# A change to a kernel

A Trainium2 kernel in Tile. Each change is traced through the code before it is run; then its result is given, and at the end why.

## The inputs

From the reference program:

~~~python
D_MODEL = 1024
BATCH = 1
SEQ = 2048
DEPTH = 2
HEAD_DIM = 64
GRID_W = 64
NQ_A = 4
NKV_A = 2
NQ_B = 4
NKV_B = 2
NH_C = 4
NQ_D = 4
NKV_D = 2
DIFF_DIM = HEAD_DIM // 2
BRANCH_W = 4 * HEAD_DIM
D_MIX = 4 * BRANCH_W
D_IN = (2 * NQ_A + 2 * NKV_A) * HEAD_DIM + (2 * NQ_B + 2 * NKV_B) * HEAD_DIM + 4 * NH_C * HEAD_DIM + (2 * NQ_D + 2 * NKV_D) * 2 * DIFF_DIM
Q_BLOCK = 128
WINDOW = 128
NA_KH = 8
NA_KW = 16
ROPE_THETA = 10000.0
EPS = 1e-6
NEG_INF = -1e30
kernel_name = "hybrid_parallel_heads_encoder"
_drawn_inputs = setup_inputs
def setup_inputs(seed: int = 0) -> dict:
    key = jax.random.key(seed)
    ks = jax.random.split(key, 14)
    f32 = jnp.float32
    nrm = lambda k, shp: jax.random.normal(k, shp, dtype=f32)
    return {
        "x": nrm(ks[0], (BATCH, SEQ, D_MODEL)),
        "norm_g": 1.0 + 0.02 * nrm(ks[1], (DEPTH, D_MODEL)),
        "w_in": nrm(ks[2], (DEPTH, D_MODEL, D_IN)) * D_MODEL ** -0.5,
        "w_out": nrm(ks[3], (DEPTH, D_MIX, D_MODEL)) * D_MIX ** -0.5,
        "qn_a": 1.0 + 0.02 * nrm(ks[4], (DEPTH, HEAD_DIM)),
        "kn_a": 1.0 + 0.02 * nrm(ks[5], (DEPTH, HEAD_DIM)),
        "sink_b": 0.5 * nrm(ks[6], (DEPTH, NQ_B)),
        "rpb_c": 0.1 * nrm(ks[7], (DEPTH, NH_C, 2 * NA_KH - 1, 2 * NA_KW - 1)),
        "lam_q1": 0.1 * nrm(ks[8], (DEPTH, DIFF_DIM)),
        "lam_k1": 0.1 * nrm(ks[9], (DEPTH, DIFF_DIM)),
        "lam_q2": 0.1 * nrm(ks[10], (DEPTH, DIFF_DIM)),
        "lam_k2": 0.1 * nrm(ks[11], (DEPTH, DIFF_DIM)),
        "subln_d": 1.0 + 0.02 * nrm(ks[12], (DEPTH, 2 * DIFF_DIM)),
        "final_g": 1.0 + 0.02 * nrm(ks[13], (D_MODEL,)),
    }
def setup_inputs(seed=0):
    import zlib
    import numpy as np
    out = dict(_drawn_inputs(seed))
    spreads = {}
    factors = {'norm_g': 4.137,
     'qn_a': 8.0,
     'kn_a': 8.0,
     'sink_b': 8.0,
     'rpb_c': 8.0,
     'lam_k1': 4.473,
     'subln_d': 8.0,
     'final_g': 2.742}
    for name, (base, spread) in spreads.items():
        noise = np.random.default_rng([zlib.crc32(name.encode()), seed]).standard_normal(out[name].shape)
        drawn = base * np.exp(spread * noise) if base else spread * noise
        out[name] = __import__('jax').numpy.asarray(drawn.astype(out[name].dtype))
    for name, factor in factors.items():
        out[name] = (out[name] * factor).astype(out[name].dtype)
    return out
~~~

## The kernel

This version passes the check below. Parts that the changes do not touch are left out, as marked.

~~~python
import math
from itertools import cycle
from contextlib import ExitStack
import numpy as np
import concourse.bass as bass
import concourse.tile as tile
from concourse import mybir
from concourse._compat import with_exitstack
from concourse.masks import make_identity
F32 = mybir.dt.float32
F32R = mybir.dt.float32r
ACTF = mybir.ActivationFunctionType
ALU = mybir.AluOpType
AX = mybir.AxisListType
PSUM = bass.MemoryType.PSUM
DRAM = bass.MemoryType.DRAM
S = 2048
D = 1024
DEPTH = 2
NT = S // 128
KD = D // 128
HALF = NT // 2
EPS = 1e-6
# ... lines 24 to 38 stand in the diff
OFF_A, OFF_B, OFF_C, OFF_D = 0, 768, 1536, 2560
def c_window(rg):
    if rg == 0:
        return 0, 9
# ... lines 43 to 45 left out
def rope_table():
    t = np.arange(S)
# ... lines 48 to 54 left out
    cc, sc = cs(t % 64, 32)
    cb, sb = cs(t, 64)
    cd, sd = cs(t, 32)
    return np.ascontiguousarray(np.concatenate([cr, cc, sr, sc, cb, sb, cd, sd], 1).astype(np.float32))
# ... lines 59 to 63 left out
def trunk_kernel(ctx, tc, x, norm_g, w_in, w_out, qn_a, kn_a, sink_b, rpb_c, lam_q1, lam_k1, lam_q2, lam_k2,
                 subln_d, final_g, rope, bmask, out, depth=DEPTH):
    nc = tc.nc
    V, A, G, PE = nc.vector, nc.scalar, nc.gpsimd, nc.tensor
    const = ctx.enter_context(tc.tile_pool(name="const", bufs=1, reuse_waits="tile"))
    lay = ctx.enter_context(tc.tile_pool(name="lay", bufs=1, reuse_waits="tile"))
    big = ctx.enter_context(tc.tile_pool(name="big", bufs=10, reuse_waits="tile"))
    big2 = ctx.enter_context(tc.tile_pool(name="big2", bufs=2, reuse_waits="tile"))
    dr = ctx.enter_context(tc.tile_pool(name="dr", bufs=1, space=DRAM))
    idr = const.tile([128, 128], F32R, name="idr")
    with tc.tile_pool(name="idp", bufs=1) as idp:
# ... lines 75 to 78 left out
    def transpose_raw(dst, src):
        PE.transpose(dst.bitcast(F32R), src, idr)
# ... lines 81 to 92 left out
    def rsqrt(pool, ss, n, inv, nm):
        me = pool.tile([128, n], F32, tag=nm + "me", name=nm + "me")
        V.tensor_scalar(me, ss, inv, EPS, op0=ALU.mult, op1=ALU.add)
        rs = pool.tile([128, n], F32, tag=nm + "rs", name=nm + "rs")
# ... lines 97 to 99 left out
    def build_rep(l, buf):
# ... lines 101 to 107 left out
        for c0, c1 in ((8, 32), (32, 57)):
            x0 = 32 - 8 * (c0 // 32) - c0 % 32
            r0 = rint[:, x0:x0 + 40]
            src = bass.AP(tensor=r0.tensor, offset=r0.offset, ap=[list(r0.ap[0]), [-1, c1 - c0], [1, 40]])
# ... lines 112 to 159 left out
    def out_proj(l, mx_d, mid=None):
        last = l == depth - 1
        with tc.tile_pool(name="ost", bufs=2, reuse_waits="tile") as ost, tc.tile_pool(name="xp", bufs=2, reuse_waits="tile") as xp, \
                tc.tile_pool(name="os", bufs=4, reuse_waits="tile") as osm, tc.tile_pool(name="ms", bufs=2, reuse_waits="tile") as msp, \
                tc.tile_pool(name="yps", bufs=4, space=PSUM, reuse_waits="tile") as yps:
# ... lines 165 to 215 left out
    wo_tiles, ms_first = [], []
# ... lines 217 to 228 left out
    for l in range(depth):
# ... lines 230 to 261 left out
        ks_d = {(g, b): dr.tile([128, 4, 256 if g == "C" else 128], F32, name=f"ks{g}{l}_{b}") for g in "ABC" for b in range(4)}
# ... lines 263 to 268 left out
        def load_w(wp, st, k, c0, w, act=False, s=None, wt=None):
            if s is None:
                s = st.tile([128, w], F32, tag="st", name="wst")
# ... lines 272 to 311 left out
        dv = dvx.enter_context(tc.tile_pool(name="dv", bufs=2, reuse_waits="tile"))
        with tc.tile_pool(name="wd", bufs=16, reuse_waits="tile") as wp, tc.tile_pool(name="st", bufs=3, reuse_waits="tile") as st:
# ... lines 314 to 325 left out
            p1 = ExitStack()
            xtp = p1.enter_context(tc.tile_pool(name="xt", bufs=2, reuse_waits="tile"))
            xh = p1.enter_context(tc.tile_pool(name="xh", bufs=2, reuse_waits="tile"))
            zp = p1.enter_context(tc.tile_pool(name="zd", bufs=2, reuse_waits="tile"))
            zps = p1.enter_context(tc.tile_pool(name="zps", bufs=4, space=PSUM, reuse_waits="tile"))
            tps = p1.enter_context(tc.tile_pool(name="tps", bufs=4, space=PSUM, reuse_waits="tile"))
            vd = big.tile([128, NT, 128], F32, tag="b", name="vd")
            for c in range(2):
                kd0.append(big2.tile([128, S], F32R, tag="b", name="kd0"))
# ... lines 335 to 349 left out
            def d_post(t, z1, z2):
                rs = rstd[l][:, t:t + 1]
                zq = zp.tile([128, 384], F32, tag="zq", name="zq")
                A.activation(zq, z1, ACTF.Copy, scale=rs)
                zg = zp.tile([128, 256], F32, tag="zg", name="zg")
                V.tensor_scalar(vd[:, t, :], z2[:, 0:128], rs, 0.0, op0=ALU.mult, op1=ALU.add)
                A.activation(zg, z2[:, 128:384], ACTF.Copy, scale=rs)
                gs = zp.tile([128, 2, 128], F32, tag="gs", name="gs")
                gate(zp, zg, gs.rearrange("p a b -> p (a b)"))
# ... lines 359 to 361 left out
                cos, sin = load_rope(zp, t, 256, 32)
                r1, r2 = rope_parts(zp, zq.rearrange("p (h w) -> p h w", h=12), 12, 32, 1, cos, sin)
                qk = zp.tile([128, 12, 32], F32, tag="qk", name="qk")
                G.tensor_tensor(qk, r1, r2, op=ALU.add)
                sp = zp.tile([128, 4, 4, 32], F32R, tag="sp", name="sp")
# ... lines 367 to 371 left out
            def d_stack(t, qk, sp):
                ts = slice(t * 128, (t + 1) * 128)
                p = tps.tile([128, 512], F32, tag="t", name="qT")
                for i in range(2):
                    PE.transpose(p[:, i * 128:(i + 1) * 128], qk[:, 4 * i:4 * i + 4, :].rearrange("p a b -> p (a b)"), idn)
                qt = zp.tile([128, 2, 2, 128], F32R, tag="qt", name="qt")
# ... lines 378 to 383 left out
                p = tps.tile([128, 512], F32, tag="t", name="kT")
# ... lines 385 to 388 left out
                k1 = zp.tile([128, 256], F32R, tag="k1", name="k1")
# ... lines 390 to 393 left out
            for t in range(NT):
                h = hs.pop(t)
                if t == WPT:
                    wb = big.tile([128, 4, 2, 256], F32R, tag="b", name="wb")
                    for k in range(4):
                        s = st.tile([128, 384], F32, tag="st", name="wst")
                        wpre.append(load_w(wp, st, k, OFF_A, 256, True, s[:, 0:256], wb[:, k]))
# ... lines 401 to 403 left out
                for c in range(2):
                    z = zps.tile([128, 384], F32, tag="z", name="z")
                    for k in range(KD):
                        for _ in in_proj_k(z, h, ws[c][k], k):
                            pass
                    zs.append(z)
                cur = d_post(t, *zs)
                if prev is not None:
# ... lines 412 to 414 left out
            p1.close()
        with tc.tile_pool(name="sm", bufs=6, reuse_waits="tile") as sm, \
                tc.tile_pool(name="ov", bufs=2, reuse_waits="tile") as ov, tc.tile_pool(name="pp", bufs=2, reuse_waits="tile") as pp, \
# ... lines 418 to 429 stand in the diff
            rr_a = lay.tile([128, NT, 4], F32, tag="rr_a", name="rr_a")
            nrr_a = lay.tile([128, NT, 4], F32, tag="nrr_a", name="nrr_a")
            def tick():
# ... lines 433 to 437 left out
            def flush():
                while later:
                    later.pop(0)[1]()
            def dense_scores(q_list, k_ap, scale, nscale, zacc, p):
                mx = sm.tile([128, 4], F32, tag="mx", name="mx")
                for j in range(4):
                    s = sps.tile([128, 512], F32, tag="s", name="S")
                    c = j * 512
                    for i, q in enumerate(q_list):
                        PE.matmul(s, lhsT=q, rhs=k_ap[:, c:c + 512], start=(i == 0), stop=(i == len(q_list) - 1))
                    V.tensor_scalar(p[:, c:c + 512], s, 1.0, None, op0=ALU.mult, op1=ALU.max, accum_out=mx[:, j:j + 1])
                    tick()
                    if j < 3:
                        yield
                nm = sm.tile([128, 1], F32, tag="nm", name="nm")
                jk = sm.tile([128, 4], F32, tag="jk", name="jk")
                V.tensor_scalar(jk, mx, nscale, None, op0=ALU.mult, op1=ALU.min, accum_out=nm)
                A.activation(p, p, ACTF.Exp, bias=nm, scale=scale, accum_out=zacc)
            def dense_front(u, i):
                p, c = u["p"], slice(i * 256, (i + 1) * 256)
                tp = next(tpool).tile([128, 512], F32, tag="t", name="PTp")
                for h in range(2):
# ... lines 460 to 466 stand in the diff
                    a = j % 2
                    PE.matmul(u["o"][a * 64:(a + 1) * 64, 0:256], lhsT=u["v"](0, j), rhs=u["p"][:, :, j * 128:(j + 1) * 128],
                              start=(n < 2), stop=(n >= NT - 2))
            def small_front(u, i):
# ... lines 471 to 483 stand in the diff
                    for h in range(2):
                        PE.matmul(u["o"][h * 64:(h + 1) * 64, u["oc"]:u["oc"] + 128], lhsT=u["v"](h, j),
                                  rhs=u["pt"][0:kw, (j * 2 + h) * 128:(j * 2 + h + 1) * 128], start=(j == 0), stop=(j == n - 1))
# ... lines 487 to 490 left out
            def finish2(gg, os, t, fb, o, fp=None, cm=None):
                tp = o if fp is None else fp()[:, 0:128]
                PE.transpose(tp, gg.rearrange("p a b -> p (a b)"), idn)
                if cm is None:
                    m = ov.tile([128, 128], F32, tag="m", name="mix")
                    V.tensor_tensor(m, tp, os, op=ALU.mult)
                    nc.sync.dma_start(out=mx_d[t][:, fb, :], in_=m)
                else:
                    rg, ch = divmod(t, 2)
                    if ch == 0:
                        cm[fb] = cm["pool"].tile([128, 4, 2, 32], F32, tag=f"mc{fb}", name="mixc")
                    m = cm[fb]
                    V.tensor_tensor(m[:, :, ch, :], tp.rearrange("p (r c) -> p r c", r=4), os.rearrange("p (r c) -> p r c", r=4), op=ALU.mult)
                    if ch == 1:
                        for k in range(2):
                            nc.sync.dma_start(out=mx_d[2 * rg + k][:, fb, :], in_=m[:, 2 * k:2 * k + 2, :, :].rearrange("p r x c -> p (r x c)"))
            def take_o(u):
                os = ov.tile([128, 128], F32, tag="os", name="os", bufs=4)
                o = u["o"]
                if u["par"]:
# ... lines 511 to 514 left out
                else:
                    A.copy(os, o[:, u["oc"]:u["oc"] + 128])
                return os
            def fin_plain(u):
                os = take_o(u)
                gg = finish(u["g"], u["rz"])
                for _ in range(u["fd"]):
                    yield
                finish2(gg, os, u["t"], u["fb"], u["o"][:, 256 + u["oc"]:384 + u["oc"]], None, u.get("cm"))
            def fin_d(u):
# ... lines 525 to 532 stand in the diff
                s2 = sm.tile([128, 2], F32, tag="s2", name="s2")
                V.tensor_tensor(s2, tp[:, 0:2], rz2, op=ALU.mult)
                V.tensor_tensor(s2, s2, rz2, op=ALU.mult)
# ... lines 536 to 544 stand in the diff
                V.reciprocal(rz, zt)
                V.tensor_scalar(rz, rz, 0.5, 0.0, op0=ALU.mult, op1=ALU.add)
                return rz
            def load_gate(g, t, i):
                gt = ov.tile([128, 128], F32, tag="gt", name="gt", bufs=7)
                if g == "C":
                    rg, ch = divmod(t, 2)
                    src = bass.AP(tensor=gc_d.tensor, offset=gc_d.offset + (256 * rg + 32 * ch) * 256 + i * 128,
                                  ap=[[16384, 4], [256, 32], [1, 128]])
                    nc.sync.dma_start(out=gt, in_=src)
                else:
                    nc.sync.dma_start(out=gt, in_=(gd_d[t] if g == "D" else gs_d[g, t])[:, i, :])
                return gt
# ... lines 558 to 565 stand in the diff
                for g in groups:
                    ends.append((ends[-1] if ends else 0) + sum(u["ns"] for u in g))
                def s_all():
                    for g in groups:
                        for u in g:
                            for _ in u["s"](u):
                                cnt[0] += 1
                                yield
                sg = s_all()
                fa = 0.0
                def fillers(n):
                    nonlocal fa
# ... lines 578 to 580 left out
                    adv(fill, k)
# ... lines 582 to 585 left out
                def slot(target):
                    fin_all()
                    n = max(0, math.ceil(target - 1e-6) - cnt[0])
                    for _ in range(n):
                        next(sg, None)
                        fillers(f_rate / n)
                    if n == 0:
                        fillers(f_rate)
                while cnt[0] < ends[0]:
                    next(sg)
# ... lines 596 to 601 stand in the diff
                    while cnt[0] < ends[k]:
                        next(sg)
                    flush()
# ... lines 605 to 613 stand in the diff
                    flush()
                    for u in g:
                        u["get_o"](u)
                    for u in g:
                        u["back"](u)
                    for u in g:
                        fins.append(u["fin"](u))
                while fins:
                    fin_all()
                    fillers(f_rate)
            def own_o(u):
                u["o"] = ops.tile([128, 512], F32, tag="o", name="O")
            def d_scores(u):
                kv, t = u["kv"], u["t"]
                q = u["qp"].tile([128, 4, 128], F32R, tag="qd", name="qd")
                for c in range(2):
                    nc.sync.dma_start(out=q[c * 64:(c + 1) * 64, :, :].bitcast(F32).rearrange("p m q -> p (m q)"),
                                      in_=qd_d[t][kv].rearrange("a d m q -> (a d) (m q)"))
                u["g"] = load_gate("D", t, kv)
                u["p"] = pp.tile([128, 2, S], F32, tag="p", name="P")
                u["rz"] = sm.tile([128, 2], F32, tag="rz2", name="rz2")
                for g in range(2):
                    zt = sm.tile([128, 2], F32, tag="zt", name="zt")
                    p1 = u["p1"].tile([128, S], F32, tag="p1", name="P1")
                    for c in range(2):
                        yield from dense_scores([q[:, g * 2 + c, :]], u["k"](c), SC32, -SC32, zt[:, c:c + 1], p1 if c else u["p"][:, g, :])
                        if c == 0:
                            yield
                    def comb(p0=u["p"][:, g, :], p1=p1, zt=zt, g=g):
                        rz = sm.tile([128, 2], F32, tag="rz", name="rz")
                        V.reciprocal(rz, zt)
                        V.tensor_copy(u["rz"][:, g:g + 1], rz[:, 0:1])
                        cf = sm.tile([128, 1], F32, tag="cf", name="cf")
                        V.scalar_tensor_tensor(cf, zt[:, 0:1], nlam, rz[:, 1:2], op0=ALU.mult, op1=ALU.mult)
# ... lines 648 to 655 stand in the diff
                    ss = sm.tile([128, H], F32, tag="ss6", name="ss6")
                    V.tensor_reduce(ss, sq, axis=AX.X, op=ALU.add)
                    return rsqrt(sm, ss, H, 1.0 / 64, "a")
                def rope_ab(grp, t, z3):
                    if grp == "A":
                        cos, sin = load_rope(zp, t, 0, 64)
                        return rope_parts(zp, z3, z3.shape[1], 64, 2, cos, sin)
                    cos, sin = load_rope(zp, t, 128, 64)
                    return rope_parts(zp, z3, z3.shape[1], 64, 1, cos, sin)
                def q_chunk(grp, t, z):
                    rs = rstd[l][:, t:t + 1]
                    zq = zp.tile([128, 256], F32, tag="zq", name="zq")
# ... lines 668 to 674 left out
                    qs = zp.tile([128, 4, 64], F32, tag="qs", name="qs", bufs=3)
# ... lines 676 to 678 left out
                def q_store(grp, t, qs):
                    p = zps.tile([128, 256], F32, tag="z", name="qT")
                    for i in range(2):
                        PE.transpose(p[:, i * 128:(i + 1) * 128], qs[:, i * 128:(i + 1) * 128], idn)
                    qt = zp.tile([128, 2, 2, 128], F32R, tag="qt", name="qt")
# ... lines 684 to 689 left out
                def kv_chunk(grp, t, z):
                    rs = rstd[l][:, t:t + 1]
                    zq = zp.tile([128, 256], F32, tag="zq", name="zkv")
                    A.activation(zq, z, ACTF.Copy, scale=rs)
                    nc.sync.dma_start(out=vs_d[grp][:, t, :], in_=zq[:, 128:256])
                    ks = zp.tile([128, 2, 64], F32, tag="ks", name="ks")
# ... lines 696 to 703 left out
                def g_chunk(grp, t, z):
                    rs = rstd[l][:, t:t + 1]
                    zg = zp.tile([128, 256], F32, tag="zq", name="zg")
                    A.activation(zg, z, ACTF.Copy, scale=rs)
                    gs = zp.tile([128, 2, 128], F32, tag="gs", name="gs")
                    gate(zp, zg, gs.rearrange("p a b -> p (a b)"))
                    nc.sync.dma_start(out=gc_d[t * 128:(t + 1) * 128, :].rearrange("p (a b) -> p a b", a=2) if grp == "C" else gs_d[grp, t],
                                      in_=gs)
                def cq_chunk(grp, t, z):
                    rs = rstd[l][:, t:t + 1]
                    qs = zp.tile([128, 4, 64], F32, tag="qs", name="qs", bufs=3)
# ... lines 715 to 717 left out
                def qc_store(t, qs):
                    p = zps.tile([128, 256], F32, tag="z", name="qT")
                    for i in range(2):
                        PE.transpose(p[:, i * 128:(i + 1) * 128], qs[:, i * 128:(i + 1) * 128], idn)
                    if t % 2 == 0:
                        qcp[0] = zp.tile([128, 2, 2, 2, 4, 32], F32R, tag="qc", name="qc", bufs=1)
                    r0 = (t % 2) * 2
                    qt = qcp[0]
                    for x in range(2):
                        px = p.rearrange("p (k r x c) -> p x k r c", k=2, r=2, x=2)[:, x]
# ... lines 728 to 738 left out
                def cv_chunk(grp, t, z):
                    zv = zp.tile([128, 256], F32, tag="zq", name="zv")
# ... lines 741 to 745 left out
                for g, off in (("A", OFF_A), ("B", OFF_B)):
                    ab += [(g, off, q_chunk), (g, off + 256, kv_chunk), (g, off + 512, g_chunk)]
                cc = [("C", OFF_C, cq_chunk), ("C", OFF_C + 256, ck_chunk), ("C", OFF_C + 512, cv_chunk), ("C", OFF_C + 768, g_chunk)]
                order = [ab[0], cc[1], ab[1], cc[2], ab[3], cc[0], ab[4], ab[2], ab[5], cc[3]]
                plan = [(c, range(h * HALF, h * HALF + HALF)) for h in range(2) for c in order]
                pend_all = []
                def build_ka0():
                    k0 = big.tile([128, S], F32R, tag="b", name="kA0")
                    kt["A"] = [k0]
                    for b in range(8):
                        kl = zp.tile([128, 2, 64], F32R, tag="kl", name="kl0")
                        nc.sync.dma_start(out=kl.bitcast(F32), in_=ks_d["A", b // 2][:, (b % 2) * 2:(b % 2) * 2 + 2, 0:64])
                        yield
                        p = zps.tile([128, 256], F32, tag="z", name="kT0")
# ... lines 760 to 764 left out
                        yield
                side = build_ka0()
                def filler():
# ... lines 768 to 772 left out
                    pend = pend_all
# ... lines 774 to 776 left out
                    wcur = wpre + [load_w(wp, st, k, plan[0][0][1], 256) for k in range(len(wpre), KD)]
                    for i, ((grp, c0, post), tiles) in enumerate(plan):
                        nxt = plan[i + 1] if i + 1 < len(plan) else None
                        wnext = []
                        if i == 6:
                            build_rep(l, zp.tile([128, 256], F32, tag="qs", name="rbuf", bufs=3))
                        for n, t in enumerate(tiles):
                            lastt = n == len(tiles) - 1
                            if t not in resident:
                                h = big.tile([128, 2, D], F32R, tag="b", name="ht2")
# ... lines 787 to 789 left out
                            z = zps.tile([128, 256], F32, tag="z", name="z")
                            for k in range(KD):
                                for _ in in_proj_k(z, h, wcur[k], k):
                                    yield
                                if k == KQ and len(pend) > 1:
                                    pend.pop(0)()
                                if k == 2 and i >= KA0:
                                    next(side, None)
                                if lastt and nxt and len(wnext) < KD:
                                    wnext.append(load_w(wp, st, len(wnext), nxt[0][1], 256))
                                yield
                            pend.append(post(grp, t, z) or (lambda: None))
                            if nxt and t not in nxt[1]:
                                resident.pop(t)
                                m = nxt[1][n] if len(nxt[1]) == len(tiles) else None
                                if m is not None and m not in resident:
                                    h = big.tile([128, 2, D], F32R, tag="b", name="ht2")
                                    nc.sync.dma_start(out=h.bitcast(F32), in_=ht_d[l, m])
                                    resident[m] = h
                            progress[0] += 1
# ... lines 810 to 816 stand in the diff
                            if (kv, c) not in kds:
                                k_ = big2.tile([128, S], F32R, tag="b", name="kdt")
                                nc.sync.dma_start(out=k_.bitcast(F32), in_=kd_d[0][:, c, :])
# ... lines 820 to 839 stand in the diff
                vt[g] = v
            def load_vc(rg):
                w0, nr = c_window(rg)
                v = big.tile([128, 2, 4, 256], F32, tag="b", name="vc")
# ... lines 844 to 846 left out
            def k_load(ql, g, b):
                kls = []
                for pr in range(2 if g == "C" else 1):
                    kl = ql.tile([128, 4, 128], F32R, tag="kl", name="kl")
                    nc.sync.dma_start(out=kl.bitcast(F32), in_=ks_d[g, b][:, :, pr * 128:(pr + 1) * 128])
                    kls.append((pr, kl))
                return kls
            def k_build(g, b, kls):
                c = slice(b * 512, (b + 1) * 512)
                for pr, kl in kls:
                    p = tps.tile([128, 512], F32, tag="t", name="kT")
                    for i in range(4):
                        transpose_raw(p[:, i * 128:(i + 1) * 128], kl[:, i, :])
                    if g != "A":
                        k0 = kt[g][2 * pr]
                        A.copy(k0[0:64, c], p[0:64, :])
                        V.tensor_tensor(k0[64:128, c], p[0:64, :], k0[0:64, c].bitcast(F32), op=ALU.subtract)
                    k1 = kt[g][2 * pr + 1]
                    A.copy(k1[64:128, c], p[64:128, :])
                    V.tensor_tensor(k1[0:64, c], p[64:128, :], k1[64:128, c].bitcast(F32), op=ALU.subtract)
            def q_batch(qst, g, t, h0, n):
                x = "A" if g == "A" else "X"
                q = qst.tile([128, n * 256], F32R, tag="q" + x, name="q", bufs=3 if g == "A" else 2)
                for hh in range(2):
                    nc.sync.dma_start(out=q[hh * 64:(hh + 1) * 64, :].bitcast(F32),
                                      in_=qc_d[t // 2][:, t % 2].rearrange("d h k a q -> d (h k a q)") if g == "C" else
                                      qs_d[g, t][:, h0:h0 + n].rearrange("d m a q -> d (m a q)"))
                if g == "C":
                    qv = q.rearrange("p (h k a q) -> p h k a q", h=2, k=2, a=2)
                    return [[qv[:, m % 2, m // 2, a, :] for m in range(4)] for a in range(2)]
                qv = q.rearrange("p (m a q) -> p m a q", a=2, q=128)
                return [[qv[:, m, a, :] for m in range(n)] for a in range(2)]
            def a_scores(u):
                kv, t = u["kv"], u["t"]
                u["pre"]()
                qh, qlo = u["q"]()
                u["g"] = load_gate("A", t, kv)
                zt = sm.tile([128, 2], F32, tag="zt", name="zt")
                u["p"] = pp.tile([128, 2, S], F32, tag="p", name="P")
                for g in range(2):
                    yield from dense_scores([qh[g], qlo[g]], kt["A"][kv], rr_a[:, t, kv * 2 + g:kv * 2 + g + 1],
                                            nrr_a[:, t, kv * 2 + g:kv * 2 + g + 1], zt[:, g:g + 1], u["p"][:, g, :])
                    if g == 0:
                        yield
                u["rz"] = half_recip(zt)
                yield
            def b_scores(u):
                kv, t = u["kv"], u["t"]
                qh, qlo = u["q"]()
                u["g"] = load_gate("B", t, kv)
                j0, j1 = max(t - 1, 0), min(t + 2, NT)
# ... lines 898 to 904 stand in the diff
                    PE.matmul(s[:, 0:n], lhsT=qh[h], rhs=kt["B"][kv][:, j0 * 128:j1 * 128], start=True, stop=False)
                    PE.matmul(s[:, 0:n], lhsT=qlo[h], rhs=kt["B"][kv][:, j0 * 128:j1 * 128], start=False, stop=True)
                    V.tensor_tensor_reduce(out=p[:, g, 0:n], in0=s[:, 0:n], in1=bm[:, mo:mo + n], scale=1.0, scalar=-3e38,
                                           op0=ALU.add, op1=ALU.max, accum_out=mx[:, g:g + 1])
                    if g == 0:
                        yield
                nm = sm.tile([128, 2], F32, tag="nm2", name="nm2")
                V.scalar_tensor_tensor(nm, mx, -SC64, nsnk[:, kv * 2:kv * 2 + 2], op0=ALU.mult, op1=ALU.min)
                es = sm.tile([128, 2], F32, tag="es", name="es")
                V.tensor_tensor(es, snk[:, kv * 2:kv * 2 + 2], nm, op=ALU.add)
                A.activation(es, es, ACTF.Exp)
                zt = sm.tile([128, 2], F32, tag="ztb", name="ztb")
                for g in range(2):
                    A.activation(p[:, g, 0:n], p[:, g, 0:n], ACTF.Exp, bias=nm[:, g:g + 1], scale=SC64, accum_out=zt[:, g:g + 1])
# ... lines 919 to 922 left out
                u["v"] = lambda h, j: vt["B"][:, j0 + j, kv * 64:(kv + 1) * 64]
                yield
            def c_scores(u):
                pr, t = u["kv"], u["t"]
                rg, ch = divmod(t, 2)
                u["pre"]()
                qh, qlo = u["q"]()
                u["g"] = load_gate("C", t, pr)
                w0, nr = c_window(rg)
# ... lines 932 to 938 stand in the diff
                    s = sps.tile([128, 512], F32, tag="s", name="Sc")
                    for i, qq in enumerate((qh, qlo)):
                        PE.matmul(s[:, 0:n].rearrange("p (r c) -> p r c", c=40), lhsT=qq[h], rhs=kc, start=(i == 0), stop=(i == 1))
                    V.tensor_tensor_reduce(out=p[:, g, 0:n], in0=s[:, 0:n], in1=bias[:, h, :], scale=1.0, scalar=-3e38,
                                           op0=ALU.add, op1=ALU.max, accum_out=mx[:, g:g + 1])
                    if g == 0:
                        yield
                nm = sm.tile([128, 2], F32, tag="nm2", name="nm2")
                V.tensor_scalar(nm, mx, -SC64, 0.0, op0=ALU.mult, op1=ALU.add)
                zt = sm.tile([128, 2], F32, tag="ztb", name="ztb")
                for g in range(2):
                    A.activation(p[:, g, 0:n], p[:, g, 0:n], ACTF.Exp, bias=nm[:, g:g + 1], scale=SC64, accum_out=zt[:, g:g + 1])
                u["rz"] = half_recip(zt)
                u["ws"] = [p[:, g, :] for g in range(2)]
                u["n"], u["kw"] = nr // 3, 120
# ... lines 954 to 985 stand in the diff
                        builds.extend((g, b, [e]) for e in kls)
                    if t < NT:
                        g = "BC"[ps]
                        nk = None
                        if ps == 0 and t % 4 == 2 and t < 14:
                            nk = "B", t // 4 + 1
# ... lines 992 to 1007 stand in the diff
                            load_bias(l, edge[3], 7, 1)
                        if ps == 1 and t == 2:
                            bint[0] = big2.tile([128, 4, 512], F32, tag="b", name="bint0")[:, :, 0:480]
                            load_bias(l, bint[0], 3, 0)
                        if ps == 0 and t == 8:
                            edge[1] = bint[1][:, :, 0:360]
# ... lines 1014 to 1022 stand in the diff
                    rg, ch = divmod(t, 2)
                    if ch == 0 and pr == 0:
                        cc_["v"] = load_vc(rg)
# ... lines 1026 to 1054 stand in the diff
_INS = ['x', 'norm_g', 'w_in', 'w_out', 'qn_a', 'kn_a', 'sink_b', 'rpb_c', 'lam_q1', 'lam_k1', 'lam_q2', 'lam_k2',
        'subln_d', 'final_g', 'rope', 'bmask']
_OUTS = [((1, 2048, 1024), 'float32')]
def constants():
    return {"rope": rope_table(), "bmask": b_mask()}
def kernel(**inputs):
# ... lines 1061 to 1063 left out
    from concourse import mybir as _mybir
    from concourse.bass_utils import run_bass_kernel_spmd as _run
    inputs = dict(inputs, **constants())
    nc = _bacc.Bacc("TRN2", target_bir_lowering=False, num_devices=1)
    arrays, args = {}, []
    for name in _INS:
        a = _np.ascontiguousarray(inputs[name])
        arrays[f"in_{name}_dram"] = a
        args.append(nc.dram_tensor(f"in_{name}_dram", a.shape, _mybir.dt.from_np(a.dtype), kind="ExternalInput").ap())
    for i, (shape, dtype) in enumerate(_OUTS):
        dt = _mybir.dt.from_np(_np.dtype(dtype))
        args.append(nc.dram_tensor(f"out_{i}_dram", shape, dt, kind="ExternalOutput").ap())
# ... lines 1076 to 1080 left out
~~~

## The check

Each version is built for the chip and then run in the instruction-level simulator with its race detector on. The run must end, and the outputs must be finite and agree with the reference within bounds. A version can fail by a data race, a semaphore race, a deadlock, NaN or inf, wrong values, a read of memory that it has not written, or a refusal by the build. The simulator fills memory that was never written with NaN and refuses most reads of bytes that still belong to an earlier tile. Tile gives a tile its slot at its first write; tiles of one tag take their slots in the order in which the code first writes them, while other ready work may be reordered; a deadlock over slots is found when the kernel is built.

## Change 1, to the kernel above

~~~diff
--- before.py
+++ after.py
@@ -24,15 +24,11 @@
 GAP2 = 2
 GAP3 = 0
 KQ = 5
-EVB = 3
-EVC = 3
 MS0 = 2
 WPT = 13
 WOU = 360
 KA0 = 16
 FR2 = 12.2
-EV3 = 3
-EVA1 = 3
 SC64 = 64.0 ** -0.5
 SC32 = 32.0 ** -0.5
 NEG = -1e30
@@ -418,12 +414,10 @@
                 tc.tile_pool(name="sps", bufs=3, space=PSUM, reuse_waits="tile") as sps, tc.tile_pool(name="ops", bufs=1, space=PSUM, reuse_waits="tile") as ops, \
                 tc.tile_pool(name="tps2", bufs=2, space=PSUM, reuse_waits="tile") as tps:
             later = []
-            ev = [0]
             vt, kt = {}, {}
             tpool = cycle([tps])
-            def evac(dst, src, mode):
-                ev[0] += 1
-                if mode and ev[0] % mode == 0:
+            def evac(dst, src, on_v):
+                if on_v:
                     V.tensor_copy(dst, src)
                 else:
                     A.copy(dst, src)
@@ -460,7 +454,7 @@
                     for a in range(2):
                         j = i * 2 + a
                         PE.transpose(tp[:, (h * 2 + a) * 128:(h * 2 + a + 1) * 128], p[:, h, j * 128:(j + 1) * 128], idn)
-                evac(p[:, :, c], tp.rearrange("p (h k) -> p h k", h=2), u["ev"])
+                evac(p[:, :, c], tp.rearrange("p (h k) -> p h k", h=2), i in u["ev"])
             def dense_back(u):
                 js = range(NT) if u["fixed"] else range(NT - 1, -1, -1)
                 for n, j in enumerate(js):
@@ -471,13 +465,13 @@
                 ws, n, kw = u["ws"], u["n"], u.get("kw", 128)
                 js = [j for j in (2 * i, 2 * i + 1) if j < n]
                 if i == 0:
-                    u["pt"] = u["ptp"].tile([128, 1024], F32, tag="pt", name="PT")
+                    u["pt"] = X["pt"].tile([128, 1024], F32, tag="pt", name="PT")
                 tp = next(tpool).tile([128, 512], F32, tag="t", name="PTp")
                 for a, j in enumerate(js):
                     for h in range(2):
                         PE.transpose(tp[0:kw, (a * 2 + h) * 128:(a * 2 + h + 1) * 128], ws[h][:, j * kw:(j + 1) * kw], idn)
                 w = len(js) * 256
-                evac(u["pt"][0:kw, i * 512:i * 512 + w], tp[0:kw, 0:w], u["ev"])
+                evac(u["pt"][0:kw, i * 512:i * 512 + w], tp[0:kw, 0:w], i in u["ev"])
             def small_back(u):
                 n, kw = u["n"], u.get("kw", 128)
                 for j in range(n):
@@ -525,8 +519,8 @@
                 os = take_o(u)
                 sq = ov.tile([128, 128], F32, tag="sq", name="sq")
                 A.activation(sq, os, ACTF.Square)
-                yield
-                yield
+                for _ in range(u.get("f1", 2)):
+                    yield
                 tp = u["fp"]()
                 PE.matmul(tp[:, 0:2], lhsT=sq, rhs=bones, start=True, stop=True)
                 rz2 = u["rz"]
@@ -536,9 +530,8 @@
                 rr = rsqrt(sm, s2, 2, 1.0 / 64, "d")
                 V.tensor_tensor(rr, rr, rz2, op=ALU.mult)
                 gg = finish(u["g"], rr)
-                yield
-                yield
-                yield
+                for _ in range(u.get("f2", 3)):
+                    yield
                 finish2(gg, os, u["t"], u["fb"], u["o"], u["fp"])
             def half_recip(zt):
                 rz = sm.tile([128, 2], F32, tag="rzh", name="rzh")
@@ -558,8 +551,9 @@
             def adv(g, n):
                 for _ in range(n):
                     next(g, None)
-            def drive(groups, gap, fill, f_rate, extra=None):
+            def drive(groups, fill, f_rate, extra):
                 fins = []
+                k3 = len(units_d)
                 cnt = [0]
                 step = [0]
                 ends = []
@@ -596,6 +590,7 @@
                     fillers(f_rate / 2)
                 for k, g in enumerate(groups):
                     nf = sum(u["nv"] for u in g)
+                    gap = g[0].get("gap", 0)
                     more = ends[k + 1] - ends[k] if k + 1 < len(groups) else 0
                     for i in range(gap):
                         slot(ends[k] + more * (i + 1) / (nf + gap))
@@ -605,9 +600,10 @@
                     i = 0
                     for u in g:
                         for f in range(u["nv"]):
-                            if extra:
+                            if k >= k3 - 1:
                                 extra(step[0])
-                            step[0] += 1
+                            if k >= k3:
+                                step[0] += 1
                             u["front"](u, f)
                             i += 1
                             slot(ends[k] + more * (gap + i) / (nf + gap))
@@ -648,8 +644,12 @@
                         V.scalar_tensor_tensor(p0, p1, cf, p0, op0=ALU.mult, op1=ALU.add)
                     later.append([2, comb])
                     yield
-            with tc.tile_pool(name="st2", bufs=5, reuse_waits="tile") as st, tc.tile_pool(name="w2", bufs=10, reuse_waits="tile") as wp, \
-                    tc.tile_pool(name="z2", bufs=2, reuse_waits="tile") as zp, tc.tile_pool(name="zps2", bufs=2, space=PSUM, reuse_waits="tile") as zps:
+            if True:
+                ph2 = ExitStack()
+                st = ph2.enter_context(tc.tile_pool(name="st2", bufs=5, reuse_waits="tile"))
+                wp = ph2.enter_context(tc.tile_pool(name="w2", bufs=10, reuse_waits="tile"))
+                zp = ph2.enter_context(tc.tile_pool(name="z2", bufs=2, reuse_waits="tile"))
+                zps = ph2.enter_context(tc.tile_pool(name="zps2", bufs=2, space=PSUM, reuse_waits="tile"))
                 def sumsq_heads(z, rs, H):
                     sq = zp.tile([128, H, 64], F32, tag="sq4", name="sq4", bufs=1)
                     A.activation(sq.rearrange("p h w -> p (h w)"), z, ACTF.Square, scale=rs)
@@ -810,7 +810,8 @@
                         wcur = wnext
                 progress = [0]
                 fill = filler()
-                with tc.tile_pool(name="p1", bufs=1, reuse_waits="tile") as p1p:
+                p1p = ph2.enter_context(tc.tile_pool(name="p1", bufs=1, reuse_waits="tile"))
+                if True:
                     kds = {(0, 0): kd0[0], (0, 1): kd0[1]}
                     def get_kd(kv):
                         def f(c):
@@ -820,20 +821,14 @@
                                 kds[kv, c] = k_
                             return kds[kv, c]
                         return f
-                    units = [dict(kv=kv, t=t, k=get_kd(kv), qp=dv, s=d_scores, par=True, ns=16, nv=8, ev=0, fin=fin_d, fb=6 + kv,
-                                  p1=p1p, fixed=False, front=dense_front, back=dense_back, get_o=own_o,
+                    units = [dict(kv=kv, t=t, k=get_kd(kv), qp=dv, s=d_scores, par=True, ns=16, nv=8, ev=(), fin=fin_d, fb=6 + kv,
+                                  p1=p1p, fixed=False, gap=GAP2, front=dense_front, back=dense_back, get_o=own_o,
                                   v=lambda h, j, kv=kv: vd[:, j, kv * 64:(kv + 1) * 64]) for kv in range(2) for t in range(NT)]
                     for u in units:
                         u["fp"] = lambda: tps.tile([128, 512], F32, tag="t", name="fin")
                     for u in units[-2:]:
-                        u["fp"] = lambda: zps.tile([128, 256], F32, tag="z", name="fin")
-                    drive([[u] for u in units], GAP2, fill, FR2)
-                for _ in fill:
-                    pass
-                for f in pend_all:
-                    f()
-                for _ in side:
-                    pass
+                        u["f1"], u["f2"] = 3, 5
+                    units_d = [[u] for u in units]
             def load_v(g):
                 v = big2.tile([128, NT, 128], F32, tag="b", name=f"v{g}")
                 nc.sync.dma_start(out=v, in_=vs_d[g])
@@ -898,7 +893,7 @@
                 n = (j1 - j0) * 128
                 mo = 0 if t > 0 else 128
                 mx = sm.tile([128, 2], F32, tag="mxb", name="mxb")
-                p = u["pp"].tile([128, 2, 384], F32, tag="p", name="Pb")
+                p = X["px"].tile([128, 2, 384], F32, tag="p", name="Pb")
                 for g in range(2):
                     h = kv * 2 + g
                     s = sps.tile([128, 512], F32, tag="s", name="Sb")
@@ -932,7 +927,7 @@
                 n = nr * 40
                 bias, vc = u["bias"]()
                 mx = sm.tile([128, 2], F32, tag="mxb", name="mxb")
-                p = u["pp"].tile([128, 2, 480], F32, tag="p", name="Pc")
+                p = X["px"].tile([128, 2, 480], F32, tag="p", name="Pc")
                 for g in range(2):
                     h = pr * 2 + g
                     kc = kt["C"][h].rearrange("p (r c) -> p r c", c=64)[:, w0:w0 + nr, 24 * ch:24 * ch + 40]
@@ -954,32 +949,46 @@
                 u["v"] = lambda h, j: vc[0:120, ch, j, (pr * 2 + h) * 64:(pr * 2 + h + 1) * 64]
                 yield
             def a_unit(kv, t, q, pre):
-                return dict(kv=kv, t=t, s=a_scores, par=True, ev=EVA1 if kv else EV3, ns=8, nv=8, fin=fin_plain, fb=kv, q=q, pre=pre,
+                return dict(kv=kv, t=t, s=a_scores, par=True, ev=(5, 6), ns=8, nv=8, fin=fin_plain, fb=kv, q=q, pre=pre,
                             front=dense_front, back=dense_back, get_o=own_o, oc=0, fixed=True, fd=4,
                             v=lambda h, j: vt["A"][:, j, kv * 64:(kv + 1) * 64])
             def pair_o(u):
                 if u["kv"] == 0:
-                    o_bc.append(ops2.tile([128, 512], F32, tag="o", name="Obc"))
+                    o_bc.append(X["ops2"].tile([128, 512], F32, tag="o", name="Obc"))
                 u["o"] = o_bc[-1]
             o_bc = []
-            def small_unit(sc, i, t, q, px, fb, ns, nv, bias=None, pre=lambda: None):
-                return dict(kv=i, t=t, s=sc, par=False, ev=EVC if sc is c_scores else EVB, ns=ns, nv=nv, fin=fin_plain, fb=fb, q=q, pp=px, bias=bias, pre=pre,
-                            front=small_front, back=small_back, get_o=pair_o, oc=128 * i, ptp=ptp, fd=5 + 2 * i)
-            with tc.tile_pool(name="qst", bufs=2, reuse_waits="tile") as qst, tc.tile_pool(name="ql", bufs=2, reuse_waits="tile") as ql, \
-                    tc.tile_pool(name="cb", bufs=1, reuse_waits="tile") as cb, tc.tile_pool(name="px", bufs=4, reuse_waits="tile") as px, \
-                    tc.tile_pool(name="pt", bufs=2, reuse_waits="tile") as ptp, \
-                    tc.tile_pool(name="ops2", bufs=1, space=PSUM, reuse_waits="tile") as ops2, \
-                    tc.tile_pool(name="tps3", bufs=1, space=PSUM, reuse_waits="tile") as tps3:
-                tpool = cycle([tps, tps, tps3])
+            def small_unit(sc, i, t, q, fb, ns, nv, bias=None, pre=lambda: None):
+                return dict(kv=i, t=t, s=sc, par=False, ev=(0, 1) if i else (), ns=ns, nv=nv, fin=fin_plain, fb=fb, q=q, bias=bias, pre=pre,
+                            front=small_front, back=small_back, get_o=pair_o, oc=128 * i, fd=5 + 2 * i)
+            X, ph3 = {}, ExitStack()
+            loaded, builds = [], []
+            bint = [None, None]
+            cc_, edge = {}, {}
+            cm, qq = {}, {}
+            def switch():
+                nonlocal tpool
+                for _ in fill:
+                    pass
+                for f in pend_all:
+                    f()
+                for _ in side:
+                    pass
+                flush()
+                ph2.close()
+                for nm, bufs in (("qst", 2), ("ql", 2), ("cb", 1), ("px", 4), ("pt", 2)):
+                    X[nm] = ph3.enter_context(tc.tile_pool(name=nm, bufs=bufs, reuse_waits="tile"))
+                for nm in ("ops2", "tps3"):
+                    X[nm] = ph3.enter_context(tc.tile_pool(name=nm, bufs=1, space=PSUM, reuse_waits="tile"))
+                ph3.enter_context(tc.manual_schedule(engines={mybir.EngineType.PE}))
+                tpool = cycle([tps, tps, X["tps3"]])
+                bint[1] = X["cb"].tile([128, 4, 480], F32, name="bint1")
+                cm["pool"] = X["cb"]
+                prep(0, 0)
+                kt["B"] = [big.tile([128, S], F32R, tag="b", name=f"kB{i}") for i in range(2)]
+                builds.extend(("B", 0, [e]) for e in k_load(X["ql"], "B", 0))
                 load_v("A")
-                kt["B"] = [big.tile([128, S], F32R, tag="b", name=f"kB{i}") for i in range(2)]
-                k_build("B", 0, k_load(ql, "B", 0))
                 load_v("B")
-                loaded, builds = [], []
-                bint = [None, cb.tile([128, 4, 480], F32, name="bint1")]
-                cc_, edge = {}, {}
-                cm = {"pool": cb}
-                qq = {}
+            if True:
                 def prep(ps, t):
                     while loaded:
                         g, b, kls = loaded.pop(0)
@@ -992,16 +1001,16 @@
                         if ps == 0 and t == 4:
                             kt["A"].append(big.tile([128, S], F32R, tag="b", name="kA1"))
                         if ps == 0 and 4 <= t < 8:
-                            loaded.append(("A", t - 4, k_load(ql, "A", t - 4)))
+                            loaded.append(("A", t - 4, k_load(X["ql"], "A", t - 4)))
                         if nk:
-                            loaded.append((*nk, k_load(ql, *nk)))
+                            loaded.append((*nk, k_load(X["ql"], *nk)))
                         if ps == 0 and t == 14:
-                            edge[0] = cb.tile([128, 4, 360], F32, tag="bedge", name="bedge")
+                            edge[0] = X["cb"].tile([128, 4, 360], F32, tag="bedge", name="bedge")
                             load_bias(l, edge[0], 0, 0)
                         if ps == 1 and t == 3:
                             load_bias(l, bint[1], 3, 1)
                         if ps == 1 and t == 8:
-                            edge[2] = cb.tile([128, 4, 360], F32, tag="bedge", name="bedge")
+                            edge[2] = X["cb"].tile([128, 4, 360], F32, tag="bedge", name="bedge")
                             load_bias(l, edge[2], 7, 0)
                         if ps == 1 and t == 14:
                             edge[3] = bint[0][:, :, 0:360]
@@ -1014,9 +1023,9 @@
                             load_bias(l, edge[1], 0, 1)
                             kt["C"] = [big.tile([128, S], F32R, tag="b", name=f"kC{i}") for i in range(4)]
                         if ps == 0 and t >= 12:
-                            loaded.append(("C", t - 12, k_load(ql, "C", t - 12)))
-                        qq["A", ps, t] = q_batch(qst, "A", t, 2 * ps, 2)
-                        qq[g, ps, t] = q_batch(qst, g, t, 0, 4)
+                            loaded.append(("C", t - 12, k_load(X["ql"], "C", t - 12)))
+                        qq["A", ps, t] = q_batch(X["qst"], "A", t, 2 * ps, 2)
+                        qq[g, ps, t] = q_batch(X["qst"], g, t, 0, 4)
                     elif ps == 0:
                         prep(1, 0)
                 def get_bias(t, pr):
@@ -1026,29 +1035,36 @@
                     if rg not in (0, 7):
                         return bint[ch], cc_["v"]
                     return edge[ch + (2 if rg else 0)], cc_["v"]
-                prep(0, 0)
                 units = []
                 for ps in range(2):
                     for t in range(NT):
                         units.append(a_unit(ps, t, lambda t=t, ps=ps: qq["A", ps, t], lambda t=t, ps=ps: prep(ps, t + 1)))
                         for i in range(2):
                             if ps == 0:
-                                units.append(small_unit(b_scores, i, t, lambda t=t: qq["B", 0, t], px, 2 + i, 2,
+                                units.append(small_unit(b_scores, i, t, lambda t=t: qq["B", 0, t], 2 + i, 2,
                                                         (min(t + 2, NT) - max(t - 1, 0) + 1) // 2))
                             else:
-                                units.append(small_unit(c_scores, i, t, lambda t=t: qq["C", 1, t], px, 4 + i, 2, 2,
+                                units.append(small_unit(c_scores, i, t, lambda t=t: qq["C", 1, t], 4 + i, 2, 2,
                                                         lambda t=t, i=i: get_bias(t, i)))
                                 units[-1]["cm"] = cm
+                def a_first(u):
+                    switch()
+                    for _ in range(3):
+                        yield
+                    yield from a_scores(u)
                 def ex3(step):
                     if builds and step % 3 == 1:
                         k_build(*builds.pop(0))
-                    if step == WOU:
+                    if step == WOU and not wo_tiles:
                         for k in range(KD):
                             if k == MS0:
                                 ms_first.append(load_split(mx_d[0].rearrange("p a b -> p (a b)"), dv, "qd"))
                             wo_tiles.append(load_split(w_out[l, k * 128:(k + 1) * 128, :], dv, "qd"))
-                with tc.manual_schedule(engines={mybir.EngineType.PE}):
-                    drive([units[i:i + 3] for i in range(0, len(units), 3)], GAP3, iter(()), 0, ex3)
+                first = units[0]
+                first["ns"] += 3
+                first["s"] = a_first
+                drive(units_d + [units[i:i + 3] for i in range(0, len(units), 3)], fill, FR2, ex3)
+                ph3.close()
         dvx.close()
         prev_mx = mx_d
     out_proj(depth - 1, prev_mx)
~~~

### Trace

1. The diff, hunk by hunk.
 - Constants: EVB, EVC, EV3 and EVA1 go.
 - `evac`: the counter goes, and a boolean now chooses VectorE or ScalarE.
 - `dense_front`/`small_front`: pass `i in u["ev"]`; the PT tile comes from `X["pt"]`.
 - `fin_d`: yields become `f1` and `f2`.
 - `drive`: one call for both phases, per-group gap, `k3 = len(units_d)`, and `extra` and `step` gated on k.
 - Pools st2, w2, z2, zps2 and p1 go onto ExitStack `ph2`; the last two D units' `fp` moves from zps to tps.
 - `b_scores`/`c_scores`: p comes from `X["px"]`.
 - `switch()`: drains the fillers, closes ph2, opens ph3 (qst, ql, cb, px, pt, ops2, tps3), enters manual PE scheduling, and queues the B block 0 key build instead of doing it.
 - `prep`: uses the X pools.
 - Last hunk: `a_first` wraps unit 0, and `ex3` gains `not wo_tiles`.

2. `evac`. D passes `()`, so ScalarE copies always. A passes `(5, 6)`, so VectorE copies at i=5 and i=6. Small units pass `(0, 1)` or `()`. Both engines may read PSUM and write SBUF in F32. The destination `p[:, :, c]` is written whole either way. Closed.

3. PSUM banks. With ph2 open: sps 3 + ops 1 + tps 2 + zps2 2 = 8 banks. After `ph2.close()`: 3 + 1 + 2 + ops2 1 + tps3 1 = 8. The 2 MiB PSUM has 8 banks per partition, as the Trainium skill's PSUM page states. The close precedes the open in `switch()`, so the total holds.

4. When does `switch()` run? `units_d` has 2*16 = 32 entries, so k3 = 32 and the groups k=0..31 are D. `while cnt[0] < ends[0]: next(sg)` leads by one group. While group k is in its front stage, `slot` advances to `ends[k] + more*(...)`, that is, through the scores of group k+1. Group 32 is A, B0, B1 at t=0. Its first `next(sg)` falls in the gap slots of group 31, where `gap=2`, and there `a_first` calls `switch()`.

5. Does closing p1 leave a later reader? `later` may hold the last D `comb`, which reads `p1`. `switch()` calls `flush()` before `ph2.close()`, so that comb is emitted first. The fins of units 30 and 31 take `tps.tile`, and tps stays open. No zps tile is asked for after the close: `fill`, `pend_all` and `side` are drained before it. Later `adv(fill, k)` meets an exhausted generator, and `next(g, None)` tolerates that. Closed.

6. Counts for the first A unit. `a_scores` yields 3 inside `dense_scores` plus 1 for g=0, then 3 plus 1 for g=1, 8 in all. `a_first` adds 3, and `first["ns"] += 3` gives 11. With B0 at 2 and B1 at 2, group 32 has 15 steps. Group 31 has nf = 8 and gap 2, so its last slot target is `ends[31] + 15*10/10`. Every score of group 32 is therefore emitted by the end of group 31's fronts.

7. Slots of `big` and `big2`. D's last back still reads vd after the switch. The tag "b" of `big` holds vd, kA0, kB0 and kB1, 4 of 10, the residents having been popped by the drained filler. `big2` gives its 2 slots to vA and vB once the kd tiles are read. Those readers, the D scores, are all emitted before `switch()`. No cycle appears here.

8. Who writes kB before the first `b_scores`? The removed line was `k_build("B", 0, k_load(ql, "B", 0))`, run before the drive. In its place stands `builds.extend(("B", 0, [e]) for e in k_load(X["ql"], "B", 0))`. That only loads kl; the writes to `kt["B"]` come from `k_build`, which is now called only in `ex3`.

9. Does `ex3` pop the entry during group 31? The guard is `if builds and step % 3 == 1`. The caller is `if k >= k3 - 1: extra(step[0])`, followed by `if k >= k3: step[0] += 1`.
 - Groups k=0..30: no call, step stays 0.
 - k=31, f=0: `extra(0)`, 0 % 3 = 0, no build. Step is not advanced, since 31 < 32.
 - k=31, f=4: `extra(0)`, no build.
 - k=31, f=7: `extra(0)`, no build.
 - k=32, f=0: `extra(0)`, no build, step becomes 1.
 - k=32, f=1: `extra(1)`, and k_build("B", 0) is at last called.

10. Could another call build it? `a_scores` runs `u["pre"]()`, that is `prep(0, 1)`. Its loop moves `loaded` into `builds` and calls no `k_build`. For t=0 and t=1 the `nk` test needs t % 4 == 2. `side` built kA0 only. `load_v` writes vt. Nothing in `switch()` calls `k_build` either.

11. The reader. In `b_scores` at t=0, j0 = 0 and j1 = 2, and the matmul takes `rhs=kt["B"][kv][:, j0 * 128:j1 * 128]`, columns 0..255 of kB0. By step 6 this is emitted within group 31, while the first write of columns 0..511 is emitted in group 32, f=1. Each kB tile is freshly made in `switch()`, and its first write gives it its slot; at this read it has no write and so no content. Dependency tracking orders a read after earlier writes only, so the later build cannot feed it. Manual PE order also keeps the matmul ahead of the build's transposes. kB1 in unit B1 is the same.

12. Remaining places. `X["px"]`, `X["pt"]` and `X["ops2"]` are filled by `switch()` before any small unit runs. ops2 is asked for in `get_o` of group 32, later still. `cm["pool"]` is set in `switch()` before `finish2`. `ph3.close()` follows the drive. `not wo_tiles` only narrows a condition. None of these fails earlier.

13. Weighing. The pool handover closes through `flush()`, the drained fillers and the close before the open. The deferred B build does not close: step is held at 0 through group 31, while `b_scores` for t=0 consumes key block 0 in that group. This holds on every schedule and in the first layer. The expected failure is a read of a key tile that nothing has written, whether met at build or as the fill pattern in simulation. A builder refusal or a NaN report would be the same fault under another name.

Verdict before the run: it reads memory that it has not written, or goes out of bounds (chance of passing: 4 in 100).

### Result

The version read memory that it had not written, or went out of bounds.

~~~text
RuntimeError: Attempt to read data for sbuf tensor kB0_14902 (id: 2311) accessed memory that's potentially conflicting with
  - ht2_8021 (line 806, id: 1232)
~~~

## Trying a fix

Steps 8 to 11 of the trace found this fault. The message's kB0_14902 (id 2311) is the key tile read by `b_scores` before block 0 is built. Its slot in pool big still counts as belonging to ht2_8021 (line 806, id 1232). The repair must build block 0 within group 31, where step is 0.

~~~diff
--- before.py
+++ after.py
@@ -1054,5 +1054,5 @@
                     yield from a_scores(u)
                 def ex3(step):
-                    if builds and step % 3 == 1:
+                    if builds and (step == 0 or step % 3 == 1):
                         k_build(*builds.pop(0))
                     if step == WOU and not wo_tiles:
~~~

The gap slots of group 31 run `switch()`, so its first front's `extra(0)` finds the queued entry and builds columns 0 to 511 of kB0 and kB1. B0 of t=0 starts at score step 12, first reached in the slot after the sixth front. Later builds keep their steps. The build takes one tps tile and releases it itself. The remaining risk is a second fault hidden in the pool handover or in the `not wo_tiles` guard, whose clearing is not printed. Chance of passing: 77 in 100.

The patched version passed the check.

The run confirms that building block 0 at step 0 removes the failure in simulation; the patched version was not run on a chip. The patched version keeps the `not wo_tiles` guard and passes with it; no run tested the guard alone, and the lines that would clear `wo_tiles` are left out. The patch cures the fault: `k_build` is now emitted at the first front of group 31, ahead of the first read. It gives up only part of the deferral.

## Why change 1 failed

The deciding rule comes from the description of the check and the message: the simulator refuses most reads of bytes that still belong to an earlier tile, so a matmul's read must follow the tile's own write of the bytes it takes. Before the change, `k_build("B", 0, k_load(ql, "B", 0))` stood ahead of the second drive, so block 0 of the B keys was written before any B score was emitted. A chip would be harmed too (not run): by the code the keys are written after the matmul that uses them, so it takes stale bytes.

The trace in hindsight. Step 9 decided it, with steps 8, 10 and 11. Recounted, the 32 D units, the 11 + 2 + 2 = 15 steps, the columns 0 to 255 and the build at group 32, f=1 all hold.

One reason in step 7 is false: the drained filler does not pop the last residents, because `resident.pop(t)` stands under `if nxt and t not in nxt[1]` and the last entry of `plan` has no `nxt`. The dictionary does not hold a slot in any case; a slot is freed after the tile's last access, so step 7's conclusion stands.

Step 7's slot tally and step 10's claim about `side` rest partly on left-out lines. Step 11's remark on manual PE order is a guess about the builder, and the finding does not need it. The patched version keeps the pool handover, the bank swap and the slot use and passes, which bears out the conclusions of steps 3, 5, 7 and 12 under the check.

To carry over. When a direct build is turned into a queued one released by a step counter, run the counter through the group in which the first reader is emitted ahead of its own fronts, and check that the release falls before that read.
